# A change to a kernel

A Trainium2 kernel in raw Bass. Each change is traced through the code before it is run; then its result is given, and at the end why.

## The inputs

From the reference program:

~~~python
D_MODEL = 1024
BATCH = 1
SEQ = 512
DEPTH = 1
HEAD_DIM = 64
RWKV_HEADS = 16
RWKV_DIM = RWKV_HEADS * HEAD_DIM
DECAY_LORA = 64
AAA_LORA = 64
GATE_LORA = 160
GN_EPS = HEAD_DIM * 1e-5
RWKV_IN = 3 * RWKV_DIM + DECAY_LORA + AAA_LORA + GATE_LORA
DIL_GROUPS = ((128, 1), (512, 4), (2048, 16))
HEADS_PER_GROUP = 4
ATTN_HEADS = 3 * HEADS_PER_GROUP
ATTN_DIM = ATTN_HEADS * HEAD_DIM
ATTN_OUT_DIM = HEADS_PER_GROUP * HEAD_DIM
IN_SPLITS = (RWKV_DIM, RWKV_DIM, RWKV_DIM, DECAY_LORA, AAA_LORA, GATE_LORA,
             ATTN_DIM, ATTN_DIM, ATTN_DIM, D_MODEL, D_MODEL)
N_IN = RWKV_IN + 3 * ATTN_DIM + 2 * D_MODEL
MEM_LEN = 256
XATTN_HEADS = 4
XATTN_HEAD_DIM = D_MODEL // XATTN_HEADS
FFN_DIM = 4 * D_MODEL
NORM_EPS = 1e-6
DEPTH_2 = 2
F_WIDTH = D_MODEL
F_GROUP_DIM = 128
F_GROUPS = F_WIDTH // F_GROUP_DIM
RET_HEADS = 4
RET_DK = D_MODEL // RET_HEADS
RET_DV = D_MODEL // RET_HEADS
RET_QK = RET_HEADS * RET_DK
RET_V = RET_HEADS * RET_DV
CHUNK = 128
N_MOD = 6
def setup_inputs(seed=0):
    out = dict(first_inputs(seed))
    for name, value in second_inputs(seed + 1).items():
        if name != "x":
            out[name + "_2"] = value
    return out
def setup_inputs(seed=0):
    import zlib
    import numpy as np
    out = dict(_drawn_inputs(seed))
    spreads = {}
    factors = {'norm_mix_g': 3.945,
     'w2': 3.452,
     'a0': 4.133,
     'k_k': 5.35,
     'k_a': 3.173,
     'gn_w': 8.0,
     'gn_b': 8.0,
     'norm_x_g': 8.0,
     'norm_mem_g': 8.0,
     'norm_ffn_g': 3.089,
     'norm1_g_2': 7.319,
     'norm2_g_2': 6.045,
     'conv_b_2': 6.457,
     'final_g_2': 2.843}
    for name, (base, spread) in spreads.items():
        noise = np.random.default_rng([zlib.crc32(name.encode()), seed]).standard_normal(out[name].shape)
        drawn = base * np.exp(spread * noise) if base else spread * noise
        out[name] = __import__('jax').numpy.asarray(drawn.astype(out[name].dtype))
    for name, factor in factors.items():
        out[name] = (out[name] * factor).astype(out[name].dtype)
    return out
~~~

## The kernel

This version passes the check below. Parts that the changes do not touch are left out, as marked.

~~~python
from contextlib import ExitStack
import numpy as np
import concourse.bass as bass
from concourse import mybir
P = 128
F32 = mybir.dt.float32
F32R = mybir.dt.float32r
ALU = mybir.AluOpType
ACT = mybir.ActivationFunctionType
AX_X = mybir.AxisListType.X
D = 1024
S = 512
M = 256
KT = D // P
TC = S // P
CH = 64
NC = S // CH
PAIRS = 8
# ... lines 19 to 27 left out
ARENA = 20128
UNIT = 1024
# ... lines 30 to 55 left out
class Plan:
# ... lines 57 to 61 left out
    def plain(self, name, weight, layer, col, n, row=0, k=KT, src="A1"):
        start, per = len(self.tiles), UNIT // P
# ... lines 64 to 84 left out
        for which, j in order:
# ... lines 86 to 91 left out
    def token_major(self, name, weight, layer, col, cols, token_tiles, src="A1"):
        start = len(self.tiles)
        for c0 in range(0, cols, 512):
            w = min(512, cols - c0)
            per = UNIT // w
            us = [self.unit("rows", weight, layer, per * P * q, col + c0, w, per) for q in range(KT // per)]
            for t in range(token_tiles):
                self.tiles.append(dict(blocks=[(us[i // per], w * (i % per), i) for i in range(KT)], src=src,
                                       rows=True, width=w, token=t, col=c0))
# ... lines 101 to 103 left out
            self.tiles[t]["bank"] = BANKS - 1
    def place(self):
        on, uses, nxt = {}, [0] * BANKS, 0
# ... lines 107 to 113 left out
    def split(self, name, buf, n, free_after, but=0):
# ... lines 115 to 137 left out
        p.tiles[t]["bank"] = j % (BANKS - 1)
# ... lines 139 to 151 left out
        p.tiles[t]["bank"] = 2 + j % 2
    p.split_halves("n_ffn", "A1", "x_q")
    before = "x_out"
# ... lines 155 to 158 left out
        before = f"down{c}"
# ... lines 160 to 174 left out
        before = f"ret_out{l}"
# ... lines 176 to 184 left out
def build_program(nc, plan, ap, out):
# ... lines 186 to 200 left out
    with ctx:
# ... lines 202 to 204 left out
        def sem(name):
            if name not in sems:
                sems[name] = ctx.enter_context(nc.semaphore(name))
            return sems[name]
# ... lines 209 to 211 left out
        with nc.sbuf_tensor("arena2", [P, 2 * KT * S], F32) as arena2:
            pass
        acts = {"A2": sb("act2", [P, 2, KT, S], F32R), "A1": sb("act1", [P, 2, KT, S], F32R)}
        with nc.sbuf_tensor("relu", [P, 2, S], F32) as RELU:
            pass
        acts["YA"] = sb("act_attn", [P, 2, 2, S], F32R)
# ... lines 218 to 220 left out
        with nc.sbuf_tensor("squares_r", [P, TC, 256], F32R) as squares_r:
# ... lines 222 to 227 left out
        with nc.sbuf_tensor("arena_r", [P, ARENA], F32R) as arena_r:
            pass
        arena = sb("arena", [P, ARENA])
        psum = ctx.enter_context(nc.psum_tensor("bank", [P, 8, 512], F32))
        banks = [psum[:, i, :] for i in range(8)]
        free_at = [0]
        def take(*shape):
            n = 1
            for x in shape:
                n *= x
            a = arena[:, free_at[0]:free_at[0] + n]
            free_at[0] += n
            assert free_at[0] <= ARENA, (free_at[0], ARENA)
            if len(shape) == 2:
                return a.rearrange("p (a b) -> p a b", b=shape[1])
            if len(shape) == 3:
                return a.rearrange("p (a b c) -> p a b c", b=shape[1], c=shape[2])
            return a
# ... lines 246 to 249 left out
        ident, ones, heads, centring, strict, incl, ident_c, reset, quads = (
            tab(n) for n in ("ident", "ones", "heads", "centre", "strict", "incl", "ident_c", "reset", "quads"))
# ... lines 252 to 255 left out
        base = free_at[0]
        free_at[0] = 0
        RAW = take(2, 520)
        LORA = take(S)
        GD = take(2, S)
        LW_DA, LW_G = take(P), take(2, P)
        R, K, V = (take(S) for _ in range(3))
        ATT_AT = free_at[0]
        SW, W, WI, WX, A_, KK, YC, BO0 = (take(S) for _ in range(8))
        DIFF, RK, CS = square_sum[:], squares[:, 0, :], squares[:, 1, :]
        AR0 = take(NC, 2, CH)
        GATES_AT = free_at[0]
        HC = NC // 2
        free_at[0] += 4 * S
        TRI, LAB, LAK = (take(HC, 2, CH) for _ in range(3))
        PX, TRIT = (take(NC, CH) for _ in range(2))
        AZ = take(NC, 2, CH)
# ... lines 273 to 278 stand in the diff
        MCX = take(NC, P)
        BK, KK_, NP_, SC_ = (take(NC, CH) for _ in range(4))
        free_at[0] = 5 * KT * S // 4 + 3 * S
        YT, YSQ, BO1 = (take(S) for _ in range(3))
# ... lines 283 to 288 stand in the diff
        PT = take(2 * 1280)
# ... lines 290 to 292 left out
        free_at[0] = GATES_AT
        GATES = take(KT, S)
        YB = take(KT, S)
        MEM = take(KT, M)
        free_at[0] = base
# ... lines 298 to 303 left out
        assert free_at[0] <= GATES_AT + KT * S
        free_at[0] = base
# ... lines 306 to 308 left out
        free_at[0] = base
# ... lines 310 to 321 left out
        assert free_at[0] <= base + 4 * UNIT + ADA * P
        free_at[0] = base
        COS = reset
        SIN = take(S)
        RET_AT = free_at[0]
# ... lines 327 to 330 left out
        RQ_LO, RK_LO = (arena_r[:, RET_AT + 2 * S * i:RET_AT + 2 * S * (i + 1)].rearrange("p (a s) -> p a s", s=S)
                        for i in range(2))
        RV_LO = arena_r[:, RET_AT + 4 * S:RET_AT + 6 * S].rearrange("p (a b) -> p a b", b=256)
        RP_LO = arena_r[:, RET_AT + 6 * S:RET_AT + 10 * S].rearrange("p (a s) -> p a s", s=S)
# ... lines 335 to 339 left out
        RQ_HI, RK_HI = acts["YA"][:, 0], acts["YA"][:, 1]
        RV_HI = squares_r[:, :, :]
        RP_HI = acts["A2"][:, :, KT - 2:KT, :]
        free_at[0] = base
        FRAW = take(2, 528)
        CONV = take(2, 2, S)
        y_scratch = nc.dram_tensor("y_scratch", (PAIRS - 1, P, S), F32).ap()
# ... lines 347 to 360 left out
        def bank_of(t):
            return tiles[t]["bank"]
# ... lines 363 to 365 left out
            for t in tiles[stages[stage][1] - 1]["on"].values():
# ... lines 367 to 370 left out
        NOW = list(range(stages["qk1"][0], stages["v1"][1])), list(range(stages["lora"][0], stages["rkv0"][1]))
# ... lines 372 to 406 left out
        for p in range(PAIRS):
            for name, e in STEPS:
                if name != "zz" or p + 1 < PAIRS:
# ... lines 410 to 424 left out
            return x.rearrange("p (d r) s -> p r d s", r=2)
# ... lines 426 to 436 stand in the diff
            SIDE_AT[key] = n
# ... lines 438 to 440 left out
        def side_made(eng, name, p):
            eng.wait_ge(sem("side_made"), sum(1 for n, _ in SIDE[:SIDE_AT[name, p] + 1] if n != "kb"))
        def rsqrt(n):
            return stats[:, n % 2, :]
        def beside(p):
            if p + 2 < PAIRS:
                return list(range(*stages[f"rkv{p + 2}"]))
            t = stages["gate_a"][0] + 4 * (p + 2 - PAIRS)
            return list(range(t, t + 4))
        NORMS = ["mix", "mem", "x", "ffn", "final", "n2_0", "n1_1", "n2_1", "out"]
# ... lines 451 to 462 left out
        def half_cols(h):
            return slice(W2 * h, W2 * (h + 1))
# ... lines 465 to 473 left out
        for p in range(PAIRS):
            last = stages[f"rkv{p + 1}"][1] - 1 if p + 1 < PAIRS else stages["gate_a"][0] + 3
            REQUESTS += [(last, 2 * TC)] * (p > 0) + [(last, 2 * TC, 3)] * (p + 1 < PAIRS)
# ... lines 477 to 488 left out
        def _(sp):
            first_up = min(u for u, _, _ in tiles[stages["up0"][0]]["blocks"])
            for u in range(n_units):
# ... lines 492 to 500 left out
                if u == 3:
                    sp.dma_start(table[:, 256:TTOTAL], ap["table"][:, 256:TTOTAL]).then_inc(sem("ld_masks"), 16)
# ... lines 503 to 513 left out
        def _(pool):
            done = [0]
            def low_weights(end):
                for u in range(done[0], min(end, n_units)):
# ... lines 518 to 523 left out
                    for c in range(0, UNIT, UNIT // 4):
                        cols = slice(c, c + UNIT // 4)
                        ins = nc.gpsimd.tensor_tensor(w_lo[:, k, cols], w_raw[:, u % RAWS, cols], w_hi[:, k, cols].bitcast(F32),
# ... lines 527 to 545 left out
        def _(pe):
            seen = {"low": 0, "weights": 0}
            def tile(t, first_conv, n=S, only=None, half=None, norm=None, scaled=True):
                T = tiles[t]
# ... lines 550 to 557 left out
                for i, (u, col, k) in enumerate(T["blocks"]):
# ... lines 559 to 572 left out
                    first, last = i == 0, i == len(T["blocks"]) - 1
# ... lines 574 to 595 left out
            def sum_last(name, n=S):
# ... lines 597 to 600 left out
                for c in range(n // P):
                    cols = slice(c * P, (c + 1) * P)
# ... lines 603 to 605 left out
                for c in range(n // P):
                    cols = slice(c * P, (c + 1) * P)
# ... lines 608 to 637 left out
            def spread_half(norm, h):
                if norm == "final":
                    pe.wait_ge(sem("both_inverses"), h + 1)
                spread(banks[7 if h else 4], W2, first=TC // 2 if norm == "final" else 0)
            def closing(name, split, norm, first=0, behind=lambda t: None):
                t0, t1 = stages[name]
                for t in range(t0 + first, t1 - TAIL):
# ... lines 645 to 665 left out
                        if h == 0 and k == 5:
                            spread_half(norm, 1)
# ... lines 668 to 683 stand in the diff
                                              rsqrt(r)[:, at:at + 1].to_broadcast([P, w]), ident,
                                              start=True, stop=True)
# ... lines 686 to 702 left out
            def gated_stage(name, one, other, done=0):
                for t in range(stages[name][0] + done, stages[name][1]):
# ... lines 705 to 729 left out
            def scores(it):
# ... lines 731 to 739 left out
                for g in range(3):
                    tl = 6 * m + g
                    k0 = max(0, c - 1) * P if g == 0 else 0
                    for e, rows in enumerate((slice(0, 64), slice(64, P))):
                        mm = nc.tensor.matmul(banks[4 * (1 - e) + g][:, 0:(c + 1) * P - k0], QK[rows, tl, c * P:(c + 1) * P],
                                              QK[rows, 3 + tl, k0:(c + 1) * P], start=True, stop=True)
# ... lines 746 to 749 left out
            def turn(it):
                pe.wait_ge(sem("att_p"), it + 1)
                pe.wait_ge(sem("att_scored"), min(it + 2, 2 * TC))
                for b, at, w in turned_banks(it):
                    for n in range(at, at + w, P):
                        e, k = divmod(n, att_width(it))
                        mm = nc.tensor.transpose(banks[b][:, n - at:n - at + P], SCS[it % 2][:, e, k:k + P], ident)
# ... lines 757 to 792 left out
            pe.wait_ge(sem("ld_masks"), 16)
# ... lines 794 to 815 left out
            def turned(name, p, src):
                o = start_group(name, p)
                for d in range(NC // 2):
                    mm = nc.tensor.transpose(o[:, 0, P * d:P * (d + 1)], src[:, P * d:P * (d + 1)], ident)
                mm.then_inc(sem("rw_made"), 1)
            def turned_a(p):
                o = start_group("tA", p)
                for c in range(NC):
                    for rows in HALVES:
                        mm = nc.tensor.matmul(o[rows, 0, CH * c:CH * (c + 1)], ARs[p % 2][rows, c, 0, :], ident_c[rows],
                                              start=True, stop=True)
                mm.then_inc(sem("rw_made"), 1)
            def centred_values(p):
                o = start_group("tV", p)
                for d in range(NC // 2):
                    cols = slice(P * d, P * (d + 1))
                    mm = nc.tensor.matmul(o[:, 0, cols], V[:, cols], centring, start=True, stop=True)
                mm.then_inc(sem("rw_made"), 1)
            def next_rates(p):
                o = start_group("zz", p)
                pe.wait_ge(sem("lw_landed"), 16 * (p + 2))
                for h, rows in enumerate(HALVES):
                    mm = nc.tensor.matmul(o[:, h, :], LW_DA[rows, :], LORA[rows, :], start=True, stop=True)
                mm.then_inc(sem("rw_made"), 1)
            def values_inside(o, p):
                for d in range(NC // 2):
                    for h in range(2):
                        for rows in HALVES:
                            nc.tensor.matmul(o[rows, h, CH * d:CH * (d + 1)], RBB[rows, d, 2 * h, :], TAZ[rows, d, h, CH:P],
                                             start=d == 0, stop=False, skip_group_check=True)
                        for r, rows in enumerate(HALVES):
                            mm = nc.tensor.matmul(o[rows, h, CH * d:CH * (d + 1)], MRK[rows, d, h, :], VT_[rows, d, h, :],
                                                  start=False, stop=2 * d + r == 0, skip_group_check=True)
                mm.then_inc(sem("rw_inside"), 1)
            def values_of_states(o, p):
                for d in range(NC // 2):
                    for h, from_rows in enumerate(HALVES):
                        for r, rows in enumerate(HALVES):
                            c = 2 * d + r
                            if c:
                                mm = nc.tensor.matmul(o[rows, h, CH * d:CH * (d + 1)], ARs[p % 2][from_rows, c, 1, :],
# ... lines 857 to 862 left out
            def side(name, p):
                if (name, p) not in SIDE_AT:
                    return
                b = banks[7]
                side_free(pe, name, p)
                head_of_row = heads[:, 0:P:CH]
                if name == "zw":
                    pe.wait_ge(sem("lw_landed"), 16 * (p + 1))
                    mm = nc.tensor.matmul(b[:], LW_DA[0:64, :], LORA[0:64, :], start=True, stop=True)
# ... lines 872 to 880 stand in the diff
                        for r, rows in enumerate(HALVES):
                            mm = nc.tensor.matmul(b[rows, 2 * c:2 * c + 2], RK[:, P * c + CH * r:P * c + CH * (r + 1)],
                                                  head_of_row, start=True, stop=True)
                elif name == "kb":
# ... lines 885 to 892 stand in the diff
                    for d in range(NC // 2):
                        mm = nc.tensor.transpose(b[:, P * d:P * (d + 1)], YT[:, P * d:P * (d + 1)], ident)
                mm.then_inc(sem("side_made"), 1)
# ... lines 896 to 899 left out
            side("zw", 0)
            next_blocks(1, range(0, 2))
            side("za", 0)
            next_blocks(1, range(2, KT))
            side("ks", 0)
# ... lines 905 to 911 stand in the diff
                while piece[0] < min(end, KT * len(filler)):
                    tile(filler[piece[0] // KT], n_mix, only=piece[0] % KT)
                    piece[0] += 1
            for p in range(PAIRS):
# ... lines 916 to 919 left out
                more = p + 1 < PAIRS
                def ahead_side(name):
                    if more:
                        side(name, p + 1)
                    else:
                        pieces(1)
                def of(x, a=None, b=None):
                    return lambda rows, d, h: x[rows, d, h, a:b]
                def left(rows, c):
                    return TRIT[rows, c, :]
# ... lines 930 to 933 left out
                def raised(l):
                    emptied(pe, f"P{l}", p)
                    emptied(pe, f"X{l - 1}", p)
                    to_tokens(f"D{l}", p, left, lambda rows, c: PX[rows, c, :])
# ... lines 938 to 945 left out
                to_tokens("aB", p, lambda rows, c: AR[rows, c, 0, :], lambda rows, c: BK[rows, c, :])
                pe.wait_ge(sem("rw_ar"), p + 1)
                to_tokens("bM", p, lambda rows, c: BK[rows, c, :], lambda rows, c: AR[rows, c, :, :], P)
# ... lines 949 to 954 stand in the diff
                below(1)
                pe.wait_ge(sem("rw_kx"), p + 1)
                to_tokens("kM", p, lambda rows, c: KK_[rows, c, :], lambda rows, c: AR[rows, c, :, :], P)
# ... lines 958 to 965 left out
                if more:
# ... lines 967 to 973 left out
                side("ty", p - 1)
# ... lines 975 to 995 left out
                ahead_side("ks")
# ... lines 997 to 999 left out
                side("zg", p - 1)
# ... lines 1001 to 1003 left out
                to_tokens("TAX", p, left, lambda rows, c: AZ[rows, c, :, :], P)
                ahead_side("kb")
# ... lines 1006 to 1009 left out
                to_heads("N", p, (lambda rows, d, h: RBB[rows, d, 2 * h + 1, :], of(TAZ, CH, P)), (of(KT_), of(VT_)))
                emptied(pe, "tB", p)
# ... lines 1012 to 1018 stand in the diff
                pieces(1)
# ... lines 1020 to 1036 left out
            emptied(pe, "Y", PAIRS - 1)
            for i in range(3):
                tile(t0 + i, splits["y_attn"][0])
            side("ty", PAIRS - 1)
            tile(t0 + 3, splits["y_attn"][0])
            tile(t0 + 4, splits["y_attn"][0])
            side("zg", PAIRS - 1)
# ... lines 1044 to 1047 left out
            for i, t in enumerate(range(*stages["mix_out"])):
                for k in range(KT):
                    if i == 4 and k == 4:
                        sum_last("mem", M)
# ... lines 1052 to 1268 left out
        def _(act):
            ahead = [0]
            counts = {}
            def done(ins, signal, wait=False):
                counts[signal] = counts.get(signal, 0) + 1
                ins.then_inc(sem(signal), 1)
                if wait:
                    act.wait_ge(sem(signal), counts[signal])
            def follow(t):
                T = tiles[t]
                again = T["rows"] and tiles[t + 1]["blocks"][0][0] == T["blocks"][0][0]
# ... lines 1280 to 1283 left out
            def cast_to(last):
                while ahead[0] <= last:
# ... lines 1286 to 1289 left out
                    nc.scalar.copy(w_hi[:, k, :], w_raw[:, u % RAWS, :]).then_inc(sem("w_high"), 1)
                    ahead[0] += 1
            def take_tile(t, dst, n=S, func=ACT.Copy, scale=1.0, b0=0):
                if t not in NOW[0] and t not in NOW[1] and not tiles[t]["rows"]:
# ... lines 1294 to 1384 left out
            def take_operand(t):
                half = int(t >= stages["qk1"][0])
                j, T = t - stages[f"qk{half}"][0], tiles[t]
                if T["rows"]:
# ... lines 1389 to 1394 left out
            act.dma_start(LW_G, ap["lora_w"][0, :, 1:3, :]).then_inc(sem("lw_g_landed"), 16)
# ... lines 1396 to 1399 left out
            def take_slot(it, part):
                for t in slot_tiles(it, part):
                    first = KT * (NOW[0] + NOW[1]).index(t)
                    if t < stages["lora"][0]:
                        if tiles[t]["rows"]:
                            cast_to(units_until(first + 5))
                        take_operand(t)
                    else:
                        to_raw(t, t - stages["lora"][0])
                    cast_to(units_until(first + KT - 1))
# ... lines 1410 to 1412 left out
            def turned_out(it):
# ... lines 1414 to 1416 left out
                for b, at, w in turned_banks(it):
                    ins = nc.scalar.copy(PT[:, at:at + w], banks[b][:, 0:w])
                done(ins, "att_turned")
            for it in range(2 * TC):
# ... lines 1421 to 1427 left out
                done(ins, "att_exp")
# ... lines 1429 to 1434 left out
            done(nc.scalar.activation(LORA[0:64, :], LORA[0:64, :], ACT.Tanh), "lora_ready")
            turned_out(2 * TC - 1)
            for i in range(2):
                done(nc.scalar.activation(GD[:, i, :], GD[:, i, :], ACT.Sigmoid), "lora_ready")
# ... lines 1439 to 1444 left out
            def key_squares(p):
                act.wait_ge(sem("rw_kk"), p + 1)
                done(nc.scalar.activation(RK, KK, ACT.Square), "rw_kk_sq")
            def decays(p, i):
# ... lines 1449 to 1454 stand in the diff
            key_squares(0)
            follow(stages["rkv1"][0] + 1)
            for i in range(3):
                decays(0, i)
# ... lines 1459 to 1464 stand in the diff
                    if p:
                        made(act, "zz", p - 1)
                    else:
                        side_made(act, "za", 0)
# ... lines 1469 to 1485 left out
                gates = [] if p + 2 < PAIRS else list(enumerate(nxt, 4 * (p + 2 - PAIRS)))
# ... lines 1487 to 1490 left out
                turned("tV", VT_)
# ... lines 1492 to 1497 stand in the diff
                follow(nxt[0])
# ... lines 1499 to 1501 left out
                if more:
                    decays(p + 1, 0)
                copied("Z", by_head(AZ[:, :, 1, :]), in_columns("Z", p, CH))
                if more:
                    decays(p + 1, 1)
                solved(4)
                if more:
                    key_squares(p + 1)
                copied("tA", AZ[:, :, 0, :], one_bank("tA").rearrange("p (c s) -> p c s", s=CH))
                if more:
# ... lines 1512 to 1518 left out
                if p:
                    act.wait_ge(sem("y_out"), p)
                    act.dma_start(y_scratch[p - 1], YO[:, (p - 1) % 2, :]).then_inc(sem(f"y_stored{(p - 1) % 2}"), 16)
                    act.dma_start(LW_G, ap["lora_w"][p, :, 1:3, :]).then_inc(sem("lw_g_landed"), 16)
                if gates:
# ... lines 1524 to 1529 stand in the diff
                copied("Y", by_token(YT.rearrange("p (d h s) -> p d h s", h=2, s=CH)), in_columns("Y", p, CH))
                if gates:
                    gate(2)
                    gate(3)
# ... lines 1534 to 1543 stand in the diff
            for j, t in enumerate(range(*stages["gate_r"])):
# ... lines 1545 to 1550 stand in the diff
                    i = counts.get("gate_ready", 0)
                    if i >= 2:
# ... lines 1553 to 1565 left out
            act.wait_ge(sem("ld_mem"), 16)
            q = splits["n_mem"][0]
            for i, t in enumerate(range(*stages["mix_out"])):
                follow(t)
                for j in range(2 * (i % 4), 2 * (i % 4) + 2):
                    if i < 4:
                        square("mem", j, MEM[:, j, :], M)
# ... lines 1573 to 1580 left out
            def take_memory(t):
                T = tiles[t]
# ... lines 1583 to 1601 left out
            for hd in range(XH):
                for c in range(TC):
                    act.wait_ge(sem("x_max"), TC * hd + c - c % 2 + 2)
                    done(nc.scalar.activation(XP[:, c, :], banks[4 + c // 2][:, M * (c % 2):M * (c % 2 + 1)], ACT.Exp,
# ... lines 1606 to 1613 left out
                for m in range(2):
                    ins = nc.scalar.copy(XPT[:, m, :], banks[m][:])
                done(ins, "x_turned")
# ... lines 1617 to 1644 left out
            for l in range(LAYERS):
                act.dma_start(DFT, ap["dft"]).then_inc(sem("fourier_tables"), 16)
                high_halves(f"n1_{l}", f"n1_{l}" if l else "final", f"fourier_in{l}", shifts_of(l, 0))
                if l == 0:
                    act.wait_ge(sem("residual_spread"), 1)
                    nc.scalar.copy(square_sum[:], banks[6][:]).then_inc(sem("residual_copied"), 1)
# ... lines 1651 to 1676 left out
                done(nc.scalar.copy(NYQUIST[0:KT, 0:HALF_WAVES], banks[4][0:KT, 0:HALF_WAVES]), "f_last_rows", wait=True)
# ... lines 1678 to 1686 left out
                def take_values(hd):
# ... lines 1688 to 1690 left out
                    for t in range(t0, t0 + TC):
# ... lines 1692 to 1695 left out
                        done(nc.scalar.activation(RV[:, c, :], src, ACT.Copy, scale=-1.0 / 256,
                                                  accum_out=ret_shift[:, c:c + 1]), "ret_meant", wait=True)
# ... lines 1698 to 1778 left out
        def _(dve):
            counts = {}
            V_ = nc.vector
            def do(ins, signal="vector_step", value=None):
                if value is None:
                    value = counts[signal] = counts.get(signal, 0) + 1
                ins.then_inc(sem(signal), 1)
                dve.wait_ge(sem(signal), value)
# ... lines 1787 to 1863 left out
            def add_half(name, j, h, scale):
# ... lines 1865 to 1870 left out
                ins = (V_.tensor_tensor(x, x, y, ALU.add) if scale is None else
# ... lines 1872 to 1936 left out
                do(V_.scalar_tensor_tensor(acts["A2"][:, 1, j, :], H[:, j, :], prm("g_mix", j),
                                           acts["A2"][:, 0, j, :].bitcast(F32), ALU.mult, ALU.subtract), "x_low")
# ... lines 1939 to 1958 left out
            do(V_.tensor_scalar(half_bias, prm("w0", 0, 16), 0.5, None, ALU.mult), "rw_zeroed")
# ... lines 1960 to 1965 left out
                do(V_.scalar_tensor_tensor(dst, DIFF, prm("mu", mu), RAW[:, i % 2, 8:8 + S], ALU.mult, ALU.add), "shift_done")
# ... lines 1967 to 1984 left out
            dve.wait_ge(sem("ld_masks"), 16)
# ... lines 1986 to 2024 left out
            def mask(m):
                return m.unsqueeze(1).unsqueeze(1).to_broadcast([P, 2, 4, CH])
# ... lines 2027 to 2030 left out
            def decay_sums(p):
                if not p:
                    dve.wait_ge(sem("side_emptied"), SIDE_AT["zw", 0] + 1)
# ... lines 2034 to 2038 left out
            def sums_before(p):
                do(V_.tensor_tensor(WX, CS, SW, ALU.subtract), "rw_cs")
            def key_statistic(p):
                side_made(dve, "ks", p)
# ... lines 2043 to 2045 left out
                do(V_.tensor_scalar(rsqrt(r), banks[7][:, 0:8], 1e-24, None, ALU.max), "stats_ready")
                side_emptied(V_.memset(spare, 0.0), "ks", p)
            def half_rates(p):
                if not p:
                    dve.wait_ge(sem("side_emptied"), SIDE_AT["za", 0] + 1)
# ... lines 2051 to 2057 left out
            def receptances(p):
                do(V_.scalar_tensor_tensor(RK, R, prm("r_k", p), K, ALU.mult, ALU.mult), "rw_rk")
            def unit_keys(p):
                spread_out()
                side_emptied(V_.tensor_tensor(KK, KK, banks[7][:], ALU.mult), "kb", p)
# ... lines 2063 to 2074 left out
                dve.wait_ge(sem("rw_w"), 3 * p + 2)
                do(V_.tensor_tensor(KK_, by_chunk(K), by_chunk(WI), ALU.mult), "rw_kx")
# ... lines 2077 to 2082 stand in the diff
            def square_sums(p):
                dve.wait_ge(sem("rw_ysq"), p + 1)
# ... lines 2085 to 2087 left out
            def normalise(p):
# ... lines 2089 to 2092 left out
                do(V_.tensor_tensor(y, y, rsqrt(r - 1).unsqueeze(2).to_broadcast([P, 8, CH]), ALU.mult), "spread", r)
            def scale_back(p, dst=YC):
                side_made(dve, "ty", p)
                side_emptied(V_.scalar_tensor_tensor(dst, banks[7][:], prm("gn_w", p), BOs[p % 2], ALU.mult, ALU.add),
                             "ty", p)
            def finish(p, src=YC):
                if p >= 2:
                    dve.wait_ge(sem(f"y_stored{p % 2}"), 16 * (p // 2))
                side_made(dve, "zg", p)
                side_emptied(V_.scalar_tensor_tensor(YO[:, p % 2, :], src, prm("gn_b", p), banks[7][:], ALU.add, ALU.mult),
                             "zg", p)
                do(V_.memset(spare, 0.0), "y_out" if p + 1 < PAIRS else "tmp_ready")
# ... lines 2105 to 2108 left out
            low(q_attn + 1)
            key_statistic(0)
# ... lines 2111 to 2117 stand in the diff
            decayed_b(0)
# ... lines 2119 to 2125 stand in the diff
                def strictly(name, dst):
                    made(dve, name, p)
# ... lines 2128 to 2144 left out
                def scanned(c):
# ... lines 2146 to 2148 left out
                    else:
                        dve.wait_ge(sem("rw_stepped"), p * (NC - 3) + c)
# ... lines 2151 to 2156 stand in the diff
                do(V_.tensor_tensor(triangle, in_columns("aB", p, CH), mask(level[:, 0, :]), ALU.mult))
                do(V_.tensor_tensor(triangle, triangle, mask(ident_c), ALU.add), "rw_emptied_v")
# ... lines 2159 to 2165 left out
                raised(1)
                if more:
# ... lines 2168 to 2179 stand in the diff
                if p:
                    scale_back(p - 1)
                raised(3)
                if more:
                    running_sums(p + 1)
                below(4)
                if more:
# ... lines 2187 to 2189 left out
                if more:
# ... lines 2191 to 2193 left out
                if more:
                    pair_difference(p + 1, 2)
                raised(5)
                if more:
# ... lines 2198 to 2200 left out
                    rated_keys(p + 1)
                if p:
# ... lines 2203 to 2209 stand in the diff
                do(V_.tensor_tensor(by_head(NP_), in_columns("N", p, CH),
                                    w_end.rearrange("p (d r) -> p r d", r=2).unsqueeze(3).to_broadcast([P, 2, 4, CH]),
# ... lines 2212 to 2219 left out
                if more:
# ... lines 2221 to 2223 left out
                scanned(5)
                if more:
# ... lines 2226 to 2232 stand in the diff
            t_attn = stages["attn_out"][0]
            def attention_out(j0, j1):
                for j in range(j0, j1):
                    evacuated(dve, stages["gate_a"][0] + j)
                    take_tile(t_attn + j, lambda b: V_.tensor_tensor(MERGED[:, j, :], GATES[:, j, :], b[:], ALU.mult))
# ... lines 2238 to 2243 stand in the diff
            dve.wait_ge(sem("ld_y"), 16)
            for j in range(PAIRS):
                if j < PAIRS - 1:
                    do(V_.tensor_copy(tmp[:, (q + j) % 2, :], YB[:, j, :]), "tmp_ready")
                else:
                    finish(PAIRS - 1, YSQ)
                if j:
                    low(q + j - 1)
            low(q + PAIRS - 1)
# ... lines 2253 to 2255 left out
            def gated_pairs(name, first, j0=0, j1=KT):
                for j in range(j0, j1):
                    g = gate()
                    evacuated(dve, plan.gates[name][0][j])
                    dst = MERGED[:, j, :] if first else g
                    take_tile(plan.gates[name][1][j], lambda b: V_.tensor_tensor(dst, g, b[:], ALU.mult))
                    if first:
# ... lines 2263 to 2275 left out
            for i in range(KT):
                if i == 4:
                    inverse_deviation("mem", M)
                for j in (range(2 * (i - 4), 2 * (i - 4) + 2) if i >= 4 else ()):
                    q = splits["n_mem"][0] + j
                    scaled_by(tmp[:, q % 2, 0:M], MEM[:, j, :], prm("g_mem", j), "tmp_ready", M)
# ... lines 2282 to 2285 left out
                for j in (range(2 * i, 2 * i + 2) if i < 4 else ()):
                    add_squares("mem", j, M)
# ... lines 2288 to 2481 left out
def constant_arrays():
    f = np.float32
    i = np.arange(P)
# ... lines 2485 to 2487 left out
    tables["ident"] = np.eye(P)
    tables["ones"] = np.ones((P, P))
    tables["heads"] = same
    tables["centre"] = np.eye(P) - same / CH
    s = np.arange(CH)
# ... lines 2493 to 2499 left out
    tables["level"] = np.concatenate(levels, 1)
    tables["ident_c"] = pos[:, None] == s[None, :]
    tables["reset"] = np.broadcast_to(np.arange(S) % CH != 0, (P, S))
    tables["quads"] = i[:, None] // ADA_ROWS == np.arange(ADA_GROUPS)[None, :]
    table = np.concatenate([np.asarray(tables[n], f) for n, _ in TABLE], 1)
    far = 1e30
    steps = i[:, None] + P - np.arange(2 * P)[None, :]
    dist = [np.where((steps >= 0) & (steps <= P), steps, far)]
    steps = i[:, None] + 3 * P - np.arange(4 * P)[None, :]
    for dilation in (4, 16):
        dist.append(np.where((steps >= 0) & (steps % dilation == 0), steps, far))
    dist = np.concatenate(dist, 1).astype(f)
# ... lines 2512 to 2514 left out
    quarter, half = np.arange(CH), np.arange(P)
    dft = [sequence_waves(i, 4 * np.arange(CH + 1))[0], sequence_waves(i, 4 * quarter[1:])[1]]
# ... lines 2517 to 2522 left out
    angle = (inv_freq[:, None] * np.arange(S, dtype=f)[None, :]).astype(f).astype(np.float64)
    rotary = np.stack([np.cos(angle), np.sin(angle)], 1).astype(f)
    strips = []
    d = np.arange(896)[None, :] - 384 - i[:, None]
# ... lines 2527 to 2529 left out
    return dict(table=table, dist=dist, dft=np.concatenate(dft, 1).astype(f), rotary=rotary,
# ... lines 2531 to 2533 left out
def pad_to(a, n):
    out = np.zeros(a.shape[:-1] + (n,), a.dtype)
    out[..., :a.shape[-1]] = a
    return out
def lay_out(inputs, plan):
# ... lines 2539 to 2545 stand in the diff
    q, v = np.concatenate(group), np.concatenate(group) + 1536
    order = np.concatenate([q[0:384], q[0:384] + 768, q[384:], q[384:] + 768, v])
    names["w_in_attn"] = w_in[:, :, 3360 + order]
    first = np.concatenate([P * g + np.arange(CH) for g in range(KT)])
    second = np.concatenate([P * g + np.append(CH, P - np.arange(1, CH)) for g in range(KT)])
    names["w_fourier_2"] = x["w_fourier_2"][:, np.concatenate([first, second]), :]
    f = np.float32
    weights = np.zeros((len(plan.source), P, UNIT), f)
    for u, src in enumerate(plan.source):
# ... lines 2555 to 2560 left out
        elif src[0] == "rows":
            _, name, layer, row, col, w, per = src
            m = names[name][layer]
            for b in range(per):
# ... lines 2565 to 2568 left out
    w2, a2, g2 = x["w2"][0], x["a2"][0], x["g2"][0]
    lora = np.zeros((PAIRS, P, 4, P), f)
# ... lines 2571 to 2578 stand in the diff
    for l in range(LAYERS):
        vec[f"norm1_{l}"], vec[f"norm2_{l}"] = x["norm1_g_2"][l], x["norm2_g_2"][l]
        vec[f"ada_b{l}"], vec[f"conv_b{l}"] = x["ada_b_2"][l], x["conv_b_2"][l]
        for i in range(3):
            vec[f"conv{i}_{l}"] = x["conv_w_2"][l, i]
    params = np.concatenate([vec[n].reshape(-1, P).T for n, _ in PARAMS], 1)
    arrays = dict(weights=weights, ada=ada, lora_w=lora, params=params, x=feature_major(x["x"][0]),
                  mem=feature_major(x["mem"][0]))
# ... lines 2587 to 2601 left out
~~~

## The check

Each version is built for the chip and then run in the instruction-level simulator with its race detector on. The run must end, and the outputs must be finite and agree with the reference within bounds. A version can fail by a data race, a semaphore race, a deadlock, NaN or inf, wrong values, a read of memory that it has not written, or a refusal by the build. The simulator fills memory that was never written with NaN and refuses most reads of bytes that still belong to an earlier tile. The race detector takes semaphore waits and drains, with what follows from them, as order. Queue order serves between TensorE's matmuls and transposes, except in the row-tile case below; on another engine it does not order a compute instruction's write after an earlier compute instruction's read, whatever the distance. It also counts as data races, when nothing orders them, two engines on one PSUM bank and 32-partition quadrant, reads included; two matmuls from different row tiles of one tiling mode into one bank and quadrant; and two Pool instructions in which different Q7 cores both read or both write the same 16 partitions, the cores being counted from each operand's start partition. A wait on an engine's compute instruction covers its earlier compute instructions. Most reads of SBUF or PSUM bytes last written under another tensor's name are refused, padding included.

## Change 1, to the kernel above

~~~diff
--- before.py
+++ after.py
@@ -273,6 +273,9 @@
         KT_, VT_, MRK = (take(HC, 2, CH) for _ in range(3))
         RBB = take(HC, 2 * 2, CH)
         TAZ = take(HC, 2, P)
+        rounded = arena_r[:, free_at[0]:free_at[0] + 4 * P].rearrange("p (a b) -> p a b", b=P)
+        LW_G_HI, LW_G_LO, HEADS_R = rounded[:, 0:2, :], rounded[:, 2, :], rounded[:, 3, :]
+        take(4 * P)
         main_arena = arena
         arena, free_at[0] = arena2, 0
         AR1 = take(NC, 2, CH)
@@ -283,6 +286,8 @@
         arena = main_arena
         ARs, BOs = (AR0, AR1), (BO0, BO1)
         YO = tmp
+        RKH, RKL, GD_LO, GD_HI = (acts["A2"][:, 1, 0, :], acts["A2"][:, 1, 1, :], acts["A2"][:, 1, 2, :],
+                                  acts["A2"][:, 1, 3:5, :])
         free_at[0] = ATT_AT
         QK = take(12, S)
         VT = take(TC, 768)
@@ -426,11 +431,10 @@
         HALVES = slice(0, CH), slice(CH, P)
         def by_chunk(a):
             return a.rearrange("p (c t) -> p c t", t=CH)
-        SIDE = [(n, 0) for n in ("zw", "za", "ks", "kb", "bo")]
+        SIDE = [(n, 0) for n in ("zw", "za", "ks", "kb")]
         for p in range(PAIRS + 1):
-            for n in ("ty", "ks", "zg", "kb", "bo"):
-                q = p - 1 if n in ("ty", "zg") else p + 1
-                if 0 <= q < PAIRS and (p, q) != (PAIRS, PAIRS):
+            for n, q in (("bo", p), ("ty", p - 1), ("ks", p + 1), ("zg", p - 1), ("kb", p + 1)):
+                if 0 <= q < PAIRS:
                     SIDE.append((n, q))
         SIDE_AT = {}
         for n, key in enumerate(SIDE):
@@ -668,16 +672,18 @@
             def spread_residual():
                 r = requests[0] - 2
                 for c in range(TC):
-                    mm = nc.tensor.matmul(banks[6][:, c * P:(c + 1) * P],
-                                          rsqrt(r + c // 2)[:, c % 2:c % 2 + 1].to_broadcast([P, P]), ident,
-                                          start=True, stop=True)
+                    mm = nc.tensor.transpose(banks[6][:, c * P:(c + 1) * P],
+                                             rsqrt(r + c // 2)[:, c % 2:c % 2 + 1].to_broadcast([P, P]), ident)
                 mm.then_inc(sem("residual_spread"), 1)
             def spread(bank, n=S, per=1, first=0):
                 requests[0] += 1
                 r = requests[0] - 1
                 pe.wait_ge(sem("inverse_ready"), r + 1)
                 for c in range(n // P):
-                    for i in range(per):
+                    if per == 1:
+                        mm = nc.tensor.transpose(bank[:, c * P:(c + 1) * P],
+                                                 rsqrt(r)[:, first + c:first + c + 1].to_broadcast([P, P]), ident)
+                    for i in range(per if per > 1 else 0):
                         w = P // per
                         at = first + per * c + i
                         mm = nc.tensor.matmul(bank[w * i:w * (i + 1), c * P:(c + 1) * P],
@@ -872,9 +878,11 @@
                 elif name == "za":
                     mm = nc.tensor.matmul(b[:], LW_DA[64:128, :], LORA[64:128, :], start=True, stop=True)
                 elif name == "zg":
-                    pe.wait_ge(sem("lw_g_landed"), 16 * (p + 1))
-                    nc.tensor.matmul(b[:], LW_G[:, 0, :], GD[:, 0, :], start=True, stop=False)
-                    mm = nc.tensor.matmul(b[:], LW_G[:, 1, :], GD[:, 1, :], start=False, stop=True)
+                    pe.wait_ge(sem("gate_weights_low"), p + 1)
+                    nc.tensor.matmul(b[:], LW_G_HI[:, 0, :], GD_HI[:, 0, :], start=True, stop=False)
+                    nc.tensor.matmul(b[:], LW_G_HI[:, 0, :], GD_LO, start=False, stop=False)
+                    nc.tensor.matmul(b[:], LW_G_LO, GD_HI[:, 0, :], start=False, stop=False)
+                    mm = nc.tensor.matmul(b[:], LW_G_HI[:, 1, :], GD_HI[:, 1, :], start=False, stop=True)
                 elif name == "ks":
                     pe.wait_ge(sem("rw_kk_sq"), p + 1)
                     for c in range(TC):
@@ -885,8 +893,9 @@
                     spread(b, per=2)
                     return
                 elif name == "bo":
-                    pe.wait_ge(sem("rw_rk"), p + 1)
-                    mm = nc.tensor.matmul(b[:], heads, RK, start=True, stop=True)
+                    pe.wait_ge(sem("rk_low"), p + 1)
+                    nc.tensor.matmul(b[:], HEADS_R, RKH, start=True, stop=False)
+                    mm = nc.tensor.matmul(b[:], HEADS_R, RKL, start=False, stop=True)
                 else:
                     requests[0] += 1
                     pe.wait_ge(sem("spread"), requests[0])
@@ -905,7 +914,6 @@
             next_blocks(2, range(0, 5))
             side("kb", 0)
             next_blocks(2, range(5, KT))
-            side("bo", 0)
             filler = [t for p in range(PAIRS) for t in beside(p)]
             piece = [0]
             def pieces_until(end):
@@ -949,6 +957,7 @@
                 pieces(2)
                 emptied(pe, "aB", p)
                 solved(0)
+                side("bo", p)
                 pieces(1)
                 emptied(pe, "aB", p)
                 emptied(pe, "bM", p)
@@ -1012,7 +1021,6 @@
                 emptied(pe, "TAX", p)
                 to_heads("RM", p, (of(TAZ, 0, CH), lambda rows, d, h: RBB[rows, d, 2 * h:2 * h + 2, :]), w=P)
                 pieces(2)
-                ahead_side("bo")
                 b = start_group("scan", p)
                 pe.wait_ge(sem("rw_mcx"), p + 1)
                 scan_step(b, 1)
@@ -1449,6 +1457,12 @@
                 act.wait_ge(sem("rw_cs"), p + 1)
                 dst, src, sign = ((W, CS, 1), (WI, CS, -1), (WX, WX, 1))[i]
                 done(nc.scalar.activation(dst, src, ACT.Exp, scale=sign * LOG_DECAY), "rw_w")
+            def high_products(p):
+                act.wait_ge(sem("rw_rk"), p + 1)
+                done(nc.scalar.copy(RKH, RK), "rk_high")
+            def high_gate_weights(p):
+                act.wait_ge(sem("lw_g_landed"), 16 * (p + 1))
+                done(nc.scalar.copy(LW_G_HI, LW_G), "lw_g_high")
             half_tanh("zw", 0, SW, 0)
             half_tanh("za", 0, A_, 8)
             high(q_attn + 1)
@@ -1459,6 +1473,9 @@
             raw(1, 0)
             raw(1, 1)
             follow(stages["rkv1"][0] + 2)
+            act.wait_ge(sem("ld_masks"), 16)
+            done(nc.scalar.copy(HEADS_R, heads), "heads_rounded", wait=True)
+            high_products(0)
             for p in range(PAIRS):
                 more = p + 1 < PAIRS
                 if more:
@@ -1492,6 +1509,10 @@
                 solved(1)
                 if more:
                     next_rates()
+                if p:
+                    high_gate_weights(p - 1)
+                else:
+                    done(nc.scalar.copy(GD_HI, GD), "gate_inputs_high")
                 if more:
                     raw(p + 1, 2)
                 solved(2)
@@ -1524,6 +1545,8 @@
                     follow(nxt[3])
                     gate(0)
                     gate(1)
+                if more:
+                    high_products(p + 1)
                 made(act, "Y", p)
                 done(nc.scalar.activation(by_token(YSQ.rearrange("p (d h s) -> p d h s", h=2, s=CH)), in_columns("Y", p, CH),
                                           ACT.Square), "rw_ysq")
@@ -1534,10 +1557,10 @@
                 if not gates:
                     raw(p + 2, 1)
                 follow(nxt[2])
+            high_gate_weights(PAIRS - 1)
             act.wait_ge(sem("y_stored0"), 16 * PAIRS // 2)
             act.wait_ge(sem("y_stored1"), 16 * (PAIRS // 2 - 1))
             act.dma_start(YB[:, 0:PAIRS - 1, :], y_scratch.rearrange("j p t -> p j t")).then_inc(sem("ld_y"), 16)
-            act.dma_start(MEM, ap["mem"]).then_inc(sem("ld_mem"), 16)
             for t in range(*stages["attn_out"]):
                 follow(t)
             q = splits["y_rwkv"][0]
@@ -1545,6 +1568,7 @@
                 evacuated(act, stages["attn_out"][0] + j)
                 take_tile(t, GATES[:, j, :], func=ACT.Sigmoid)
                 high(q + j)
+            act.dma_start(MEM, ap["mem"]).then_inc(sem("ld_mem"), 16)
             act.dma_start(H, ap["x"]).then_inc(sem("ld_x"), 16)
             def gates(t_gates):
                 for t in t_gates:
@@ -2077,6 +2101,20 @@
             def chunk_ends(p):
                 dve.wait_ge(sem("rw_w"), 3 * p + 1)
                 do(V_.tensor_copy(w_ends[:, p % 2, :], by_chunk(W)[:, :, CH - 1]))
+            def low_products(p):
+                dve.wait_ge(sem("rk_high"), p + 1)
+                do(V_.tensor_tensor(RKL, RK, RKH.bitcast(F32), ALU.subtract), "rk_low")
+            def low_gate_inputs():
+                dve.wait_ge(sem("gate_inputs_high"), 1)
+                do(V_.tensor_tensor(GD_LO, GD[:, 0, :], GD_HI[:, 0, :].bitcast(F32), ALU.subtract))
+                rows = slice(32, 64)
+                do(V_.tensor_tensor(GD_HI[rows, 1, :], GD[rows, 1, :], GD_HI[rows, 1, :].bitcast(F32), ALU.subtract))
+            def low_gate_weights(p):
+                dve.wait_ge(sem("lw_g_high"), p + 1)
+                do(V_.tensor_tensor(LW_G_LO, LW_G[:, 0, :], LW_G_HI[:, 0, :].bitcast(F32), ALU.subtract))
+                rows = slice(64, 96)
+                do(V_.tensor_tensor(LW_G_HI[rows, 1, :], LW_G[rows, 1, :], LW_G_HI[rows, 1, :].bitcast(F32), ALU.subtract),
+                   "gate_weights_low")
             def bonus(p):
                 side_made(dve, "bo", p)
                 side_emptied(V_.tensor_tensor(BOs[p % 2], banks[7][:], V, ALU.mult), "bo", p)
@@ -2111,7 +2149,6 @@
             half_rates(0)
             scaled_rates(0)
             rated_keys(0)
-            receptances(0)
             unit_keys(0)
             rated_unit_keys(0)
             decayed_a(0)
@@ -2119,7 +2156,7 @@
             decayed_r(0)
             decayed_k(0)
             chunk_ends(0)
-            bonus(0)
+            receptances(0)
             for p in range(PAIRS):
                 AR = ARs[p % 2]
                 more = p + 1 < PAIRS
@@ -2151,6 +2188,7 @@
                     do(V_.scalar_tensor_tensor(SC_[:, c + 1, :], slot_of("scan", p)[:, 0, CH * c:CH * (c + 1)],
                                                w_end[:, c:c + 1], NP_[:, c, :], ALU.mult, ALU.add),
                        "rw_emptied_v" if last else "rw_state")
+                low_products(p)
                 if more:
                     pair_difference(p + 1, 0)
                 made(dve, "aB", p)
@@ -2168,12 +2206,16 @@
                     pair_mixed(p + 1, 0)
                 if p:
                     norm_statistic(p - 1)
+                bonus(p)
                 below(2)
                 raised(2)
                 if more:
                     decay_sums(p + 1)
                 if p:
                     normalise(p - 1)
+                    low_gate_weights(p - 1)
+                else:
+                    low_gate_inputs()
                 below(3)
                 if more:
                     half_rates(p + 1)
@@ -2203,7 +2245,6 @@
                     finish(p - 1)
                 if more:
                     decayed_r(p + 1)
-                    receptances(p + 1)
                     unit_keys(p + 1)
                     rated_unit_keys(p + 1)
                 made(dve, "N", p)
@@ -2226,7 +2267,7 @@
                     decayed_a(p + 1)
                 scanned(6)
                 if more:
-                    bonus(p + 1)
+                    receptances(p + 1)
                     decayed_b(p + 1)
                     decayed_k(p + 1)
             q = splits["y_rwkv"][0]
@@ -2238,6 +2279,7 @@
             square_sums(PAIRS - 1)
             norm_statistic(PAIRS - 1)
             normalise(PAIRS - 1)
+            low_gate_weights(PAIRS - 1)
             attention_out(0, 3)
             scale_back(PAIRS - 1, YSQ)
             attention_out(3, KT)
@@ -2539,7 +2581,8 @@
     x = {k: np.asarray(v) for k, v in inputs.items()}
     w_in = x["w_in"]
     names = dict(x)
-    names["w_in_lora"] = pad_to(w_in[:, :, 3072:3360], 384)
+    thrice = np.concatenate([np.arange(3360), np.arange(3328, 3360), np.arange(3328, 3360)])
+    names["w_in_lora"] = pad_to(w_in[:, :, thrice[3072:]], 384)
     order = np.concatenate([np.arange(P) + 1024 * s + P * p for p in range(PAIRS) for s in range(3)])
     names["w_in_pair"] = w_in[:, :, order]
     group = [np.arange(P) + P * (2 * g + half) for half in range(2) for g in range(3)]
@@ -2571,8 +2614,8 @@
     for p in range(PAIRS):
         c = slice(P * p, P * (p + 1))
         lora[p, 0:64, 0], lora[p, 64:128, 0] = w2[:, c], a2[:, c]
-        lora[p, :, 1], lora[p, 0:32, 2] = g2[0:128, c], g2[128:160, c]
-    vec = {"g_mix": x["norm_mix_g"], "mu": pad_to(x["shift_mu"], 27 * P), "w0": x["w0"], "a0": x["a0"],
+        lora[p, :, 1], lora[p, 0:96, 2] = g2[0:128, c], np.tile(g2[128:160, c], (3, 1))
+    vec = {"g_mix": x["norm_mix_g"], "mu": pad_to(x["shift_mu"][:, thrice], 27 * P), "w0": x["w0"], "a0": x["a0"],
            "k_k": x["k_k"], "k_a": x["k_a"], "r_k": x["r_k"], "gn_w": x["gn_w"], "gn_b": x["gn_b"],
            "g_x": x["norm_x_g"], "g_mem": x["norm_mem_g"], "g_ffn": x["norm_ffn_g"], "g_final": x["norm_final_g"],
            "c": np.tile(x["c_2"].reshape(ADA_CHUNKS, ADA_ROWS), (1, ADA_GROUPS)), "g_out": x["final_g_2"]}
~~~

### Trace

1. Hunks, in order.
 - Layout: `rounded` takes 512 words of `arena_r` after `TAZ`; RKH, RKL, GD_LO and GD_HI go on low slots 0 to 4 of `acts["A2"]`.
 - `SIDE`: "bo" of pair p moves to iteration p.
 - `spread_residual` and `spread` with per=1: matmul by `ident` becomes a transpose.
 - PE: "zg" becomes four matmuls behind `gate_weights_low`; "bo" two behind `rk_low`. `side("bo", 0)` and `ahead_side("bo")` go, `side("bo", p)` comes after `solved(0)`.
 - ACT: `high_products`, `high_gate_weights`, HEADS_R, the GD_HI copy, a later MEM load.
 - DVE: `low_products`, `low_gate_inputs`, `low_gate_weights`; `bonus` and `receptances` move.
 - Host: gate rows 128 to 159 are laid three times.

2. Layout. With `free_at[0] = 0`: RAW 1040, LORA 512, GD 1024, LW_DA 128, LW_G 256, R/K/V 1536 give ATT_AT 4496. Eight S blocks give 8592 and AR0 gives GATES_AT 9616. Adding 2048, 1536, 1024, 1024, 1536, 1024, 512 gives 18320, so `rounded` is words 18320 to 18832, below ARENA 20128.
 On `arena2`, AR1, MCX and four 512-word blocks fill 0 to 4096. YT starts at 5120 + 1536 = 6656. A2 low slots 0 to 4 are 4096 to 6656, which meet neither.

3. Does a later buffer run over the new areas? GATES is 9616 to 13712, YB 13712 to 17808, MEM 17808 to 19856. YB misses `rounded`; MEM covers it. The MEM load now follows the `gate_r` loop, whose `take_tile` needs PE tiles. PE issues attn_out tile `t0 + 4`, then `side("zg", PAIRS - 1)`, with the remaining stages behind it. Matmuls complete in program order (the Trainium skill, TensorE page), so a finished `gate_r` tile places the last LW_G_HI read before the load.

4. Names. LW_G_HI, LW_G_LO and HEADS_R are written and read through `arena_r`; RKH, RKL, GD_LO and GD_HI through `act2`. The bitcast reads keep the same tensors. Each matmul pairs two F32R operands, and each is output as F32R by an ACT copy or a DVE subtraction.

5. SIDE order against PE and DVE. The list is zw0, za0, ks0, kb0, then per p: bo p, ty p-1, ks p+1, zg p-1, kb p+1. PE at p=0: bo0, ks1, kb1. At p=3: bo3, ty2, ks4, zg2, kb4. At p=7: bo7, ty6, zg6; then ty7, zg7. DVE empties through `bonus(p)`, `scale_back(p-1)`, `key_statistic(p+1)`, `finish(p-1)`, `unit_keys(p+1)` (the printed calls; `key_statistic`'s call in the loop is left out). The sequences agree. "bo" makes no spread request, so the request count keeps its order.

6. Can "bo" hang? PE waits `rk_low` p+1, from DVE `low_products(p)` at the iteration's head. That waits `rk_high` p+1, from ACT before `made(act, "Y", p-1)`, which waits `rw_rk` p+1 from `receptances(p)` just after `scanned(6)` of p-1. Y needs state 7, itself made by `scanned(6)`, so ACT would block there anyway. For p=0, ACT finishes all three `decays(0, i)` and `follow(rkv1+2)` before `high_products(0)`; DVE reaches `receptances(0)` without later ACT work. No cycle appears.

7. RK is shared with `key_squares`. Does ACT's Square overwrite RK while ACT's own copy or DVE's subtraction still reads it? Queue order would not serve. `key_squares(p+1)` waits `rw_kk` p+2, and DVE makes that KK after `low_products(p)`, which had waited for `rk_high`. Both reads are therefore ordered before the write. Conversely `receptances(p+1)` writes RK after `key_statistic(p+1)`, which waits for the "ks" matmuls.

8. RKH and RKL rewrites. `high_products(p+1)` follows `receptances(p+1)`, after `bonus(p)`, which waited on "bo" p. `low_products(p+1)` follows `bonus(p)` too. `bonus(p)` reads V before the printed `pair_difference(p + 1, 2)`, so V is still pair p's. K and R for `receptances(p+1)` are already mixed and rated; decayed_r only consumes R.

9. Gate weights. `high_gate_weights(p-1)` waits 16*p: at p=1, 16 from the first load; at p=4, 64; the last waits 128, from the load issued at p=7. Reload of LW_G follows `y_out` p, which DVE's `finish(p-1)` raises after `low_gate_weights(p-1)`. Rewriting LW_G_HI at p follows `y_out` p-1, seen in iteration p-1 and raised after zg p-2. For pair 7, ACT saw `y_out` 7. `gate_weights_low` is raised before PE's wait in each iteration; DVE's wait needs ACT past `solved(1)` only, and its `decay_sums` just before already depends on ACT's next rates.

10. Gate inputs. GD_HI reads GD that ACT's Sigmoid wrote with `done(...)` and no wait. Is it ordered? The passing PE read GD in zg with no `lora_ready` wait there, so an earlier PE wait must cover the Sigmoids. By the GD copy ACT has waited for several PE products. The exact PE wait line is left out; nothing printed contradicts it. DVE then rewrites rows 32 to 63, start-aligned with both inputs.

11. Values. Row block 0 gives hi·hi, 32 to 63 lo·hi, 64 to 95 hi·lo. Rows 96 up multiply zero weights, so sigmoid(0) there is harmless. `thrice[3072:]` has 352 columns, padded to 384; mu has 3424, padded to 3456. HEADS_R is a 0/1 table, and hi plus lo restores RK closely.

12. Low slots after the loop. If the split of y_rwkv lands on A2, could `low(q+3)` overwrite GD_HI before zg 7? It depends on ACT's `high(q+3)`, behind `gate_r` tile 3, behind zg 7.

13. Transposes. Input, identity and PSUM output are fp32, [128,128]; a broadcast column transposed gives the same rows as the product by `ident`. Nothing accumulates, and `mm` remains defined for per=1.

14. The removed `ahead_side("bo")` also drops one `pieces(1)` at p=7. `pieces_until` exists to catch up, but its calls are left out.

15. Weighing: no fault was reached. The riskiest new access is RK shared between ACT's copy, DVE's subtraction and the next Square; `low_products` waiting for `rk_high` before the later `rw_kk` closes it. Remaining doubt lies in the GD read and the filler pieces, whose lines are left out. The forecast is a pass.

Verdict before the run: it passes the check (chance of passing: 77 in 100).

### Result

The version passed the check. It also gave the right result on a Trainium2 chip.

## Why change 1 passed

A near version failed with a data race:

~~~text
RaceCondition: Single-core race (core 0)
WRITE(arena) without proper synchronization with prior op WRITE(arena_r) which is Activation instruction #388, but this WRITE is only synchronized with Activation instructions through #382. The current op is SDMA packets on HWDGE queue of Activation (qActDynamicHW) engines 0,1,2,3,4,5,6,7,8,9,10,11,12,13,14,15 (#31 on engine 0).
Prior Instruction I-24076 : ACT TensorCopy wait:S[lw_g_landed]>=128 out=[dt.float32r@arena_r_set+18832:[[20128, 128], [1, 256]]] in=[dt.float32@arena_set+2704:[[20128, 128], [1, 256]]]  update:S[lw_g_high]++1
[cut]
~~~

From that version to this one:

~~~diff
--- before.py
+++ after.py
@@ -1562,5 +1562,4 @@
             act.wait_ge(sem("y_stored1"), 16 * (PAIRS // 2 - 1))
             act.dma_start(YB[:, 0:PAIRS - 1, :], y_scratch.rearrange("j p t -> p j t")).then_inc(sem("ld_y"), 16)
-            act.dma_start(MEM, ap["mem"]).then_inc(sem("ld_mem"), 16)
             for t in range(*stages["attn_out"]):
                 follow(t)
@@ -1570,4 +1569,5 @@
                 take_tile(t, GATES[:, j, :], func=ACT.Sigmoid)
                 high(q + j)
+            act.dma_start(MEM, ap["mem"]).then_inc(sem("ld_mem"), 16)
             act.dma_start(H, ap["x"]).then_inc(sem("ld_x"), 16)
             def gates(t_gates):
~~~

The easiest break was MEM lying over the new buffer. `rounded` is words 18832 to 19344 of the arena and MEM is 17808 to 19856. Both LW_G_HI and the MEM load go through the ACT queue, but the load is a DMA, and issue order there does not put it after ACT's own copy.

In the near version the load stood right after the YB load, a few lines below `high_gate_weights(PAIRS - 1)`. The message names that pair: the copy #388, waiting `lw_g_landed` >= 128 and writing `arena_r` at 18832, against an `arena` write by DMA synchronized only through #382. The rule: a DMA write needs a semaphore path from the earlier write or, where the writer's engine issues the DMA, an explicit drain between them.

Here the load follows the `gate_r` loop. Its `take_tile` needs PE tiles behind `side("zg", PAIRS - 1)`. That side waits `gate_weights_low` 8, which DVE raises after waiting `lw_g_high` 8, the increment of that very copy. The same chain puts the reads of LW_G_HI, LW_G_LO and HEADS_R before the load, since matmuls complete in program order (the Trainium skill, TensorE page). The YB load can stay early as far as `rounded` goes: YB ends at 17808, and `YB[:, 0:PAIRS - 1, :]` fills only seven of its eight slots, 13712 to 17296. The near version on a chip: not run.

The trace in hindsight. The forecast was right. Step 3 decided it. Step 2 is false: "1536, 1024, 512 gives 18320" counts `TAZ = take(HC, 2, P)` as 512, but 4 × 2 × 128 is 1024. So `rounded` is not "words 18320 to 18832" but 18832 to 19344, as the message's offset shows. It still fits under ARENA and under MEM, so step 3 stands. Step 3 spelled out the reads; the copy's own order follows through the waits in step 9. Steps 3, 5, 7, 10, 12 and 14 rest partly on left-out lines: PE's issue of the `gate_r` tiles, the `key_statistic` call, the KK writer, the wait covering the Sigmoids, the place of the y_rwkv split, and the `pieces_until` calls. The pass settles these for the runs made.

To carry over. When a new buffer lies under one that a later DMA loads, check that a semaphore chain or an explicit drain orders the DMA after the buffer's last writer and readers, even when the writer's engine issues the DMA.
